# Placement of the attention scratch region in SBUF: the end of the shared rotary buffers and the start of the per-mixer buffers

A Trainium2 kernel in raw Bass, reviewed for correctness before it was run.

## The reference

~~~python
import jax, jax.numpy as jnp
from jax import lax
import numpy as np
D_MODEL = 1024
BATCH = 1
SEQ = 256
DEPTH = 4
DEC_BATCH = 1
DEC_SEQ = 64
PAST_LEN = 128
CHUNK = 64
N_MIXERS = 3
N_A = (DEPTH + 2) // 3
N_B = (DEPTH + 1) // 3
N_C = DEPTH // 3
NORM_EPS = 1e-6
ROPE_THETA = 500000.0
Q_BLOCK = 128
A_HEADS = 16
A_HEAD_DIM = 64
A_KV_HEADS = 2
A_ROT = A_HEAD_DIM // 4
IDX_HEADS = 8
IDX_DIM = 64
IDX_ROT = IDX_DIM // 4
TOPK_MAX = 256
A_O_Q = A_HEADS * A_HEAD_DIM
A_O_K = A_O_Q + A_KV_HEADS * A_HEAD_DIM
A_O_V = A_O_K + A_KV_HEADS * A_HEAD_DIM
A_O_QI = A_O_V + IDX_HEADS * IDX_DIM
A_O_KI = A_O_QI + IDX_DIM
A_IN = A_O_KI + IDX_HEADS
B_HEAD_DIM = 64
B_HEADS = D_MODEL // B_HEAD_DIM
B_DECAY_LORA = 64
B_ICL_LORA = 64
B_GATE_LORA = 128
B_GN_EPS = 64e-5
C_HEADS = 16
C_NOPE = 64
C_ROPE = 32
C_V = 64
C_Q_RANK = 512
C_KV_RANK = 256
C_IN = C_Q_RANK + C_KV_RANK + C_ROPE
D_FF = 2816
CONV_W = 3
kernel_name = 'hybrid_dsa_rwkv7_mla_convffn_step'
F32 = jnp.float32
def _rmsnorm(x, g):
    xf = x.astype(F32)
    xf = xf * lax.rsqrt(jnp.mean(xf * xf, axis=-1, keepdims=True) + NORM_EPS)
    return xf.astype(x.dtype) * g
def _rope(x, pos, rot):
    half = rot // 2
    inv = ROPE_THETA ** (-jnp.arange(half, dtype=F32) / half)
    ang = pos.astype(F32)[:, None] * inv[None, :]
    shape = (ang.shape[0],) + (1,) * (x.ndim - 3) + (half,)
    cos = jnp.cos(ang).reshape(shape).astype(x.dtype)
    sin = jnp.sin(ang).reshape(shape).astype(x.dtype)
    x1 = x[..., :half]
    x2 = x[..., half:rot]
    return jnp.concatenate([x1 * cos - x2 * sin, x1 * sin + x2 * cos, x[..., rot:]], axis=-1)
def _query_blocks(fn, qs, pos):
    T = pos.shape[0]
    qb = Q_BLOCK if T % Q_BLOCK == 0 else T
    nb = T // qb
    split = lambda a: jnp.moveaxis(a.reshape((a.shape[0], nb, qb) + a.shape[2:]), 1, 0)
    out = lax.map(lambda args: fn(*args), tuple(split(a) for a in qs) + (pos.reshape(nb, qb),))
    out = jnp.moveaxis(out, 0, 1)
    return out.reshape((out.shape[0], T) + out.shape[3:])
def _chunk_limit(pos_q):
    return (pos_q // CHUNK + 1) * CHUNK
def _dsa_mixer(h, pos, past_k, past_v, past_ki, w_in, w_out):
    Bn, T, _ = h.shape
    q, k, v, qi, ki, wi = jnp.split(h @ w_in, [A_O_Q, A_O_K, A_O_V, A_O_QI, A_O_KI], axis=-1)
    q = _rope(q.reshape(Bn, T, A_HEADS, A_HEAD_DIM), pos, A_ROT)
    k = _rope(k.reshape(Bn, T, A_KV_HEADS, A_HEAD_DIM), pos, A_ROT)
    v = v.reshape(Bn, T, A_KV_HEADS, A_HEAD_DIM)
    qi = _rope(qi.reshape(Bn, T, IDX_HEADS, IDX_DIM), pos, IDX_ROT)
    ki = _rope(ki, pos, IDX_ROT)
    k_all = jnp.concatenate([past_k, k], axis=1)
    v_all = jnp.concatenate([past_v, v], axis=1)
    ki_all = jnp.concatenate([past_ki, ki], axis=1).astype(F32)
    L = k_all.shape[1]
    top = min(TOPK_MAX, L // 4)
    group = A_HEADS // A_KV_HEADS
    scale = A_HEAD_DIM ** -0.5
    iscale = (IDX_HEADS * IDX_DIM) ** -0.5
    key_pos = jnp.arange(L)
    gather = jax.vmap(lambda rows, idx: rows[idx])
    def block(qb, qib, wib, pb):
        n = pb.shape[0]
        dots = jax.nn.relu(jnp.einsum('bthd,bsd->bths', qib.astype(F32), ki_all))
        score = jnp.einsum('bth,bths->bts', wib.astype(F32), dots) * iscale
        limit = _chunk_limit(pb)
        score = jnp.where((key_pos[None, :] < limit[:, None])[None], score, -jnp.inf)
        _, sel = lax.top_k(score, top)
        valid = sel < limit[None, :, None]
        kg = gather(k_all, sel)
        vg = gather(v_all, sel)
        qg = qb.reshape(Bn, n, A_KV_HEADS, group, A_HEAD_DIM)
        logits = jnp.einsum('btkgd,btskd->btkgs', qg, kg).astype(F32) * scale
        logits = jnp.where(valid[:, :, None, None, :], logits, -jnp.inf)
        prob = jax.nn.softmax(logits, axis=-1).astype(vg.dtype)
        o = jnp.einsum('btkgs,btskd->btkgd', prob, vg)
        return o.reshape(Bn, n, A_HEADS * A_HEAD_DIM)
    o = _query_blocks(block, (q, qi, wi), pos)
    return o @ w_out, k, v, ki
def _wkv7_scan(S0, r, decay, k, v, a_vec, b_vec):
    def step(S, inp):
        rt, wt, kt, vt, at, bt = inp
        sa = jnp.einsum('bhij,bhj->bhi', S, at)
        S = S * wt[:, :, None, :] + sa[..., None] * bt[:, :, None, :] + vt[..., None] * kt[:, :, None, :]
        return S, jnp.einsum('bhij,bhj->bhi', S, rt)
    xs = tuple(jnp.moveaxis(t, 1, 0) for t in (r, decay, k, v, a_vec, b_vec))
    S, ys = lax.scan(step, S0, xs)
    return jnp.moveaxis(ys, 0, 1), S
def _rwkv7_mixer(h, shift_prev, S0, mu, w_rkv, w0, w1, w2, a0, a1, a2, g1, g2, k_k, k_a, r_k, ln_w, ln_b, w_out):
    Bn, T, D = h.shape
    h_prev = jnp.concatenate([shift_prev[:, None, :], h[:, :-1]], axis=1)
    xx = h_prev - h
    xm = h[:, :, None, :] + xx[:, :, None, :] * mu
    xr, xw, xk, xv, xa, xg = [xm[:, :, i] for i in range(6)]
    r = xr @ w_rkv[0]
    k = xk @ w_rkv[1]
    v = xv @ w_rkv[2]
    w_log = -jax.nn.softplus(-(w0 + jnp.tanh(xw @ w1) @ w2)) - 0.5
    decay = jnp.exp(-jnp.exp(w_log.astype(F32)))
    a = jax.nn.sigmoid(a0 + (xa @ a1) @ a2)
    g = jax.nn.sigmoid(xg @ g1) @ g2
    hs = lambda t: t.reshape(Bn, T, B_HEADS, B_HEAD_DIM)
    kk = hs(k * k_k).astype(F32)
    kk = kk / jnp.maximum(jnp.sqrt(jnp.sum(kk * kk, axis=-1, keepdims=True)), 1e-12)
    k = k * (1 + (a - 1) * k_a)
    a_h = hs(a).astype(F32)
    y, S = _wkv7_scan(S0.astype(F32), hs(r).astype(F32), hs(decay), hs(k).astype(F32),
                      hs(v).astype(F32), -kk, kk * a_h)
    mean = jnp.mean(y, axis=-1, keepdims=True)
    var = jnp.mean(jnp.square(y - mean), axis=-1, keepdims=True)
    y = ((y - mean) * lax.rsqrt(var + B_GN_EPS)).reshape(Bn, T, D).astype(h.dtype) * ln_w + ln_b
    bonus = jnp.sum(hs(r) * hs(k) * r_k, axis=-1, keepdims=True) * hs(v)
    y = y + bonus.reshape(Bn, T, D)
    return (y * g) @ w_out, h[:, -1], S.astype(h.dtype)
def _mla_mixer(h, pos, past_lat, past_rope, w_in, g_q, g_kv, w_uq, w_ukv, w_out):
    Bn, T, _ = h.shape
    cq, ckv, kpe = jnp.split(h @ w_in, [C_Q_RANK, C_Q_RANK + C_KV_RANK], axis=-1)
    q = (_rmsnorm(cq, g_q) @ w_uq).reshape(Bn, T, C_HEADS, C_NOPE + C_ROPE)
    q_nope = q[..., :C_NOPE]
    q_pe = _rope(q[..., C_NOPE:], pos, C_ROPE)
    lat = _rmsnorm(ckv, g_kv)
    kpe = _rope(kpe, pos, C_ROPE)
    lat_all = jnp.concatenate([past_lat, lat], axis=1)
    kpe_all = jnp.concatenate([past_rope, kpe], axis=1)
    L = lat_all.shape[1]
    kv = (lat_all @ w_ukv).reshape(Bn, L, C_HEADS, C_NOPE + C_V)
    k_nope = kv[..., :C_NOPE]
    v = kv[..., C_NOPE:]
    scale = (C_NOPE + C_ROPE) ** -0.5
    key_pos = jnp.arange(L)
    def block(qn, qp, pb):
        logits = (jnp.einsum('bthd,bshd->bhts', qn, k_nope)
                  + jnp.einsum('bthr,bsr->bhts', qp, kpe_all)).astype(F32) * scale
        adm = key_pos[None, :] < _chunk_limit(pb)[:, None]
        logits = jnp.where(adm[None, None], logits, -jnp.inf)
        prob = jax.nn.softmax(logits, axis=-1).astype(v.dtype)
        return jnp.einsum('bhts,bshd->bthd', prob, v).reshape(Bn, pb.shape[0], C_HEADS * C_V)
    o = _query_blocks(block, (q_nope, q_pe), pos)
    return o @ w_out, lat, kpe
def _conv_ffn(h, conv_prev, w_up, w_conv, b_conv, w_down):
    T = h.shape[1]
    u = h @ w_up
    u_pad = jnp.concatenate([conv_prev, u], axis=1)
    c = b_conv + sum(u_pad[:, j:j + T] * w_conv[j] for j in range(CONV_W))
    gate, val = jnp.split(c, 2, axis=-1)
    return (jax.nn.silu(gate) * val) @ w_down, u_pad[:, T:]
def _trunk(x, pos, st, w):
    new = {name: [] for name in ('a_k', 'a_v', 'a_idx', 'b_wkv', 'b_shift', 'c_lat', 'c_rope', 'ffn')}
    for i in range(DEPTH):
        j = i // N_MIXERS
        kind = i % N_MIXERS
        hn = _rmsnorm(x, w['n_mix'][i])
        if kind == 0:
            out, k, v, ki = _dsa_mixer(hn, pos, st['a_k'][j], st['a_v'][j], st['a_idx'][j],
                                       w['a_w_in'][j], w['a_w_out'][j])
            new['a_k'].append(k)
            new['a_v'].append(v)
            new['a_idx'].append(ki)
        elif kind == 1:
            out, shift, S = _rwkv7_mixer(hn, st['b_shift'][j], st['b_wkv'][j], w['b_mu'][j], w['b_w_rkv'][j],
                                         w['b_w0'][j], w['b_w1'][j], w['b_w2'][j], w['b_a0'][j], w['b_a1'][j],
                                         w['b_a2'][j], w['b_g1'][j], w['b_g2'][j], w['b_k_k'][j], w['b_k_a'][j],
                                         w['b_r_k'][j], w['b_ln_w'][j], w['b_ln_b'][j], w['b_w_out'][j])
            new['b_shift'].append(shift)
            new['b_wkv'].append(S)
        else:
            out, lat, kpe = _mla_mixer(hn, pos, st['c_lat'][j], st['c_rope'][j], w['c_w_in'][j], w['c_g_q'][j],
                                       w['c_g_kv'][j], w['c_w_uq'][j], w['c_w_ukv'][j], w['c_w_out'][j])
            new['c_lat'].append(lat)
            new['c_rope'].append(kpe)
        x = x + out
        out, cbuf = _conv_ffn(_rmsnorm(x, w['n_ffn'][i]), st['ffn'][i], w['f_w_up'][i], w['f_w_conv'][i],
                              w['f_b_conv'][i], w['f_w_down'][i])
        new['ffn'].append(cbuf)
        x = x + out
    y = _rmsnorm(x, w['n_final'])
    return y, {name: jnp.stack(rows, axis=0) for name, rows in new.items()}
def setup_inputs(seed: int = 0) -> dict:
    key = jax.random.key(seed)
    ks = list(jax.random.split(key, 48))
    def nrm(shape, scale):
        return jax.random.normal(ks.pop(), shape, F32) * scale
    def unif(shape, lo, hi):
        return jax.random.uniform(ks.pop(), shape, F32, lo, hi)
    D = D_MODEL
    F2 = 2 * D_FF
    return {
        'x_prompt': nrm((BATCH, SEQ, D), 1.0),
        'x_sample': nrm((DEC_BATCH, DEC_SEQ, D), 1.0),
        'cache_a_k': nrm((N_A, DEC_BATCH, PAST_LEN, A_KV_HEADS, A_HEAD_DIM), 1.0),
        'cache_a_v': nrm((N_A, DEC_BATCH, PAST_LEN, A_KV_HEADS, A_HEAD_DIM), 1.0),
        'cache_a_idx': nrm((N_A, DEC_BATCH, PAST_LEN, IDX_DIM), 1.0),
        'state_b_wkv': nrm((N_B, DEC_BATCH, B_HEADS, B_HEAD_DIM, B_HEAD_DIM), 0.1),
        'state_b_shift': nrm((N_B, DEC_BATCH, D), 1.0),
        'cache_c_latent': nrm((N_C, DEC_BATCH, PAST_LEN, C_KV_RANK), 1.0),
        'cache_c_rope': nrm((N_C, DEC_BATCH, PAST_LEN, C_ROPE), 1.0),
        'state_ffn_conv': nrm((DEPTH, DEC_BATCH, CONV_W - 1, F2), 1.0),
        'n_mix': 1.0 + nrm((DEPTH, D), 0.02),
        'n_ffn': 1.0 + nrm((DEPTH, D), 0.02),
        'n_final': 1.0 + nrm((D,), 0.02),
        'a_w_in': nrm((N_A, D, A_IN), D ** -0.5),
        'a_w_out': nrm((N_A, A_HEADS * A_HEAD_DIM, D), (A_HEADS * A_HEAD_DIM) ** -0.5),
        'b_mu': unif((N_B, 6, D), 0.0, 1.0),
        'b_w_rkv': nrm((N_B, 3, D, D), D ** -0.5),
        'b_w0': unif((N_B, D), -5.0, 1.0),
        'b_w1': nrm((N_B, D, B_DECAY_LORA), D ** -0.5),
        'b_w2': nrm((N_B, B_DECAY_LORA, D), 0.1 * B_DECAY_LORA ** -0.5),
        'b_a0': nrm((N_B, D), 0.1),
        'b_a1': nrm((N_B, D, B_ICL_LORA), D ** -0.5),
        'b_a2': nrm((N_B, B_ICL_LORA, D), 0.1 * B_ICL_LORA ** -0.5),
        'b_g1': nrm((N_B, D, B_GATE_LORA), D ** -0.5),
        'b_g2': nrm((N_B, B_GATE_LORA, D), B_GATE_LORA ** -0.5),
        'b_k_k': 0.85 + nrm((N_B, D), 0.02),
        'b_k_a': 1.0 + nrm((N_B, D), 0.02),
        'b_r_k': nrm((N_B, B_HEADS, B_HEAD_DIM), 0.1),
        'b_ln_w': 1.0 + nrm((N_B, D), 0.02),
        'b_ln_b': nrm((N_B, D), 0.01),
        'b_w_out': nrm((N_B, D, D), D ** -0.5),
        'c_w_in': nrm((N_C, D, C_IN), D ** -0.5),
        'c_g_q': 1.0 + nrm((N_C, C_Q_RANK), 0.02),
        'c_g_kv': 1.0 + nrm((N_C, C_KV_RANK), 0.02),
        'c_w_uq': nrm((N_C, C_Q_RANK, C_HEADS * (C_NOPE + C_ROPE)), C_Q_RANK ** -0.5),
        'c_w_ukv': nrm((N_C, C_KV_RANK, C_HEADS * (C_NOPE + C_V)), C_KV_RANK ** -0.5),
        'c_w_out': nrm((N_C, C_HEADS * C_V, D), (C_HEADS * C_V) ** -0.5),
        'f_w_up': nrm((DEPTH, D, F2), D ** -0.5),
        'f_w_conv': nrm((DEPTH, CONV_W, F2), CONV_W ** -0.5),
        'f_b_conv': nrm((DEPTH, F2), 0.01),
        'f_w_down': nrm((DEPTH, D_FF, D), D_FF ** -0.5),
    }
def reference(x_prompt, x_sample, cache_a_k, cache_a_v, cache_a_idx, state_b_wkv, state_b_shift,
              cache_c_latent, cache_c_rope, state_ffn_conv, n_mix, n_ffn, n_final, a_w_in, a_w_out,
              b_mu, b_w_rkv, b_w0, b_w1, b_w2, b_a0, b_a1, b_a2, b_g1, b_g2, b_k_k, b_k_a, b_r_k,
              b_ln_w, b_ln_b, b_w_out, c_w_in, c_g_q, c_g_kv, c_w_uq, c_w_ukv, c_w_out,
              f_w_up, f_w_conv, f_b_conv, f_w_down):
    w = dict(n_mix=n_mix, n_ffn=n_ffn, n_final=n_final, a_w_in=a_w_in, a_w_out=a_w_out,
             b_mu=b_mu, b_w_rkv=b_w_rkv, b_w0=b_w0, b_w1=b_w1, b_w2=b_w2, b_a0=b_a0, b_a1=b_a1,
             b_a2=b_a2, b_g1=b_g1, b_g2=b_g2, b_k_k=b_k_k, b_k_a=b_k_a, b_r_k=b_r_k,
             b_ln_w=b_ln_w, b_ln_b=b_ln_b, b_w_out=b_w_out, c_w_in=c_w_in, c_g_q=c_g_q,
             c_g_kv=c_g_kv, c_w_uq=c_w_uq, c_w_ukv=c_w_ukv, c_w_out=c_w_out,
             f_w_up=f_w_up, f_w_conv=f_w_conv, f_b_conv=f_b_conv, f_w_down=f_w_down)
    Bp, Tp, D = x_prompt.shape
    dt = x_prompt.dtype
    st_prompt = dict(
        a_k=jnp.zeros((N_A, Bp, 0, A_KV_HEADS, A_HEAD_DIM), dt),
        a_v=jnp.zeros((N_A, Bp, 0, A_KV_HEADS, A_HEAD_DIM), dt),
        a_idx=jnp.zeros((N_A, Bp, 0, IDX_DIM), dt),
        b_wkv=jnp.zeros((N_B, Bp, B_HEADS, B_HEAD_DIM, B_HEAD_DIM), dt),
        b_shift=jnp.zeros((N_B, Bp, D), dt),
        c_lat=jnp.zeros((N_C, Bp, 0, C_KV_RANK), dt),
        c_rope=jnp.zeros((N_C, Bp, 0, C_ROPE), dt),
        ffn=jnp.zeros((DEPTH, Bp, CONV_W - 1, 2 * D_FF), dt))
    st_sample = dict(a_k=cache_a_k, a_v=cache_a_v, a_idx=cache_a_idx, b_wkv=state_b_wkv,
                     b_shift=state_b_shift, c_lat=cache_c_latent, c_rope=cache_c_rope,
                     ffn=state_ffn_conv)
    pos_prompt = jnp.arange(Tp, dtype=jnp.int32)
    pos_sample = cache_a_k.shape[2] + jnp.arange(x_sample.shape[1], dtype=jnp.int32)
    y_prompt, sp = _trunk(x_prompt, pos_prompt, st_prompt, w)
    y_sample, ss = _trunk(x_sample, pos_sample, st_sample, w)
    return (y_prompt, y_sample,
            sp['a_k'], ss['a_k'], sp['a_v'], ss['a_v'], sp['a_idx'], ss['a_idx'],
            sp['b_wkv'], ss['b_wkv'], sp['b_shift'], ss['b_shift'],
            sp['c_lat'], ss['c_lat'], sp['c_rope'], ss['c_rope'],
            sp['ffn'], ss['ffn'])
_drawn_inputs = setup_inputs
def setup_inputs(seed=0):
    import zlib
    import numpy as np
    out = dict(_drawn_inputs(seed))
    spreads = {}
    factors = {'n_final': 2.942,
     'b_w1': 6.067,
     'b_w2': 6.168,
     'b_k_k': 3.574,
     'b_ln_w': 2.688,
     'b_ln_b': 4.655,
     'c_g_q': 7.336,
     'c_g_kv': 2.909}
    for name, (base, spread) in spreads.items():
        noise = np.random.default_rng([zlib.crc32(name.encode()), seed]).standard_normal(out[name].shape)
        drawn = base * np.exp(spread * noise) if base else spread * noise
        out[name] = __import__('jax').numpy.asarray(drawn.astype(out[name].dtype))
    for name, factor in factors.items():
        out[name] = (out[name] * factor).astype(out[name].dtype)
    return out
~~~

## The kernel before

This version failed with a data race:

~~~text
RaceCondition: Single-core race (core 0)
WRITE(KT_86) without proper synchronization with prior op WRITE(qsin_85) which is DVE instruction #29, but this WRITE is only synchronized with DVE instructions through #28.
Prior Instruction I-12755 : DVE StreamShuffle wait:S[tile_evac]>=2 out=[dt.float32@qsin_85_set+320:[[640, 128], [1, 320]]] in=[dt.float32@qraw_83_set+320:[[640, 128], [1, 320]]] mask=(8, 9, 10, 11, 12, 13, 14, 15, 0, 1, 2, 3, 4, 5, 6, 7, 16, 17, 18, 19, 20, 21, 22, 23, 24, 25, 26, 27, 28, 29, 30, 31)  update:S[swap_done]++1
Current Instruction I-772 :  PL TensorTensor wait:S[cos_done]>=1 out=[dt.float32@KT_86_set+128:[[896, 128], [1, 320]]] in=[dt.float32@qcos_84_set:[[640, 128], [1, 320]], dt.float32@qsin_85_set:[[640, 128], [1, 320]]] op=AluOpType.add  update:S[rope_done]++1
~~~

Parts that the change does not touch are left out, as marked.

~~~python
from contextlib import ExitStack
import numpy as np
import concourse.bass as bass
from concourse import mybir
F32 = mybir.dt.float32
F32R = mybir.dt.float32r
ALU = mybir.AluOpType
ACT = mybir.ActivationFunctionType
D, KD = 1024, 8
SEQ, DEC, PAST = 256, 64, 128
T = DEC + SEQ
KEYS = PAST + T
DEPTH, DFF = 4, 2816
NF = DFF // 128
TG = T + 2
EPS = 1e-6
PAIRS = 8
EARLY = 3
SLOT = 2304
CHUNK = 64
REPLACED, INVALID, OFF = -3.3e38, -2.0e38, -1e30
A_SCALE, I_SCALE, C_SCALE = 64 ** -0.5, 512 ** -0.5, 96 ** -0.5
DECAY = -float(np.exp(np.float32(-0.5)))
VECS = [("f_w_conv", 4 * 3 * 44), ("f_b_conv", 4 * 44), ("state_ffn_conv", 4 * 2 * 44), ("n_mix", 32), ("n_ffn", 32),
# ... lines 25 to 30 left out
NVEC = _n
VGROUPS = -(-NVEC // 128)
CONSTS = [("ident", 128), ("ones", 128), ("headsum", 128), ("place", 96),
# ... lines 34 to 40 left out
NCONST = _n
# ... lines 42 to 47 left out
    put("ones", np.ones((128, 128)))
    h = np.arange(128) // 64
    put("headsum", (h[:, None] == h[None, :]).astype(np.float32))
    pos = np.concatenate([PAST + np.arange(DEC), np.arange(SEQ)]).astype(np.float32)
    def tables(rot):
        half = rot // 2
        inv = np.float32(500000.0) ** (-np.arange(half, dtype=np.float32) / np.float32(half))
        ang = (pos[:, None] * inv[None, :]).astype(np.float32)
        return np.cos(ang).T, np.sin(ang).T
    def rotate(rot, base, n, m):
        p = np.zeros((n, m), np.float32)
        half = rot // 2
        for b in base:
            for i in range(half):
                p[b + i + half, b + i] = 1.0
                p[b + i, b + i + half] = 1.0
        return p
    place = np.zeros((128, 96), np.float32)
    place[96 + np.arange(32), 64 + np.arange(32)] = 1.0
    put("place", place)
    rot = rotate(32, (64,), 96, 96)
    placed = np.zeros((128, 96), np.float32)
    placed[96:128] = rot[64:96]
    put("place_rot", placed)
    cos, sin = tables(16)
    ca, sa = np.ones((128, T), np.float32), np.zeros((128, T), np.float32)
    for b in (0, 64):
        ca[b:b + 8], ca[b + 8:b + 16] = cos, cos
        sa[b:b + 8], sa[b + 8:b + 16] = -sin, sin
    put("cos_a", ca)
    put("sin_a", sa)
    cos, sin = tables(32)
    cc, sc = np.ones((96, T), np.float32), np.zeros((96, T), np.float32)
    cc[64:80], cc[80:96], sc[64:80], sc[80:96] = cos, cos, -sin, sin
    put("cos_c", cc)
    put("sin_c", sc)
    q = np.arange(128)
    in0 = np.arange(128)[None, :] < ((q // 64 + 1) * 64)[:, None]
    in1 = np.arange(256)[None, :] < (((q + 128) // 64 + 1) * 64)[:, None]
    put("valid0", np.where(in0, 0.0, INVALID))
    put("valid1", np.where(in1, 0.0, INVALID))
    put("off0", np.where(in0, 0.0, OFF))
    put("off1", np.where(in1, 0.0, OFF))
    r, s = (np.arange(128) % 64)[:, None], np.arange(64)[None, :]
    sub = (r // 16) == (s // 16)
    put("m_diag", (sub & (s < r)).astype(np.float32))
    put("m_off", (~sub & (s < r)).astype(np.float32))
    put("mt_diag", (sub & (r < s)).astype(np.float32))
    put("mt_strict", (r < s).astype(np.float32))
    put("mt_incl", (r <= s).astype(np.float32))
    put("eye", (r == s).astype(np.float32))
    keep = np.ones((128, T), np.float32)
    keep[:, ::CHUNK] = 0.0
    put("scan_keep", keep)
    put("eps", np.broadcast_to(np.array([EPS, 64e-5, 0.0], np.float32), (128, 3)))
    return c
DOWN_ORDER = [(0, 0), (1, 0), (0, 1), (1, 1)] + [(m, half) for m in range(2, KD) for half in range(2)]
SWAP_A = list(range(8, 16)) + list(range(8)) + list(range(16, 32))
SWAP_C = list(range(16, 32)) + list(range(16))
class Slab:
    def __init__(self, kind, idx, kt, w, loads, chunks):
        self.kind, self.idx, self.kt, self.w, self.loads, self.chunks = kind, idx, kt, w, loads, chunks
        self.layer = None
def vec_rows(ap):
    names = "abcdef"[:len(ap.shape)]
    flat = ap if len(ap.shape) == 1 else ap.rearrange(f"{' '.join(names)} -> ({' '.join(names)})")
    return flat.rearrange("(r q) -> r q", q=128)
UNITS = ((0, 128), (128, 384), (384, 512), (512, 768), (768, 960))
def build(nc, i_, o_):
    slabs, first_slab = [], {}
    def begin(key):
        first_slab[key] = len(slabs)
    def cols(w, c0, n, k0=0, kt=None):
        kt = kt or w.shape[0] // 128
        return w[k0 * 128:(k0 + kt) * 128, c0:c0 + n].rearrange("(k p) n -> p k n", p=128)
    def plain(kind, key, w, n_cols, width, chunks, kt):
        begin((key, kind))
        for j in range(n_cols // width):
            slabs.append(Slab(kind, j, kt, width, [(0, cols(w, j * width, width))], chunks))
    for layer in range(DEPTH):
        mixer, inst = layer % 3, layer // 3
        start = len(slabs)
        if mixer == 0:
            w = i_["a_w_in"][inst]
            begin((layer, "mix"))
            k, v, ki, wi = 1024, 1152, 1792, 1856
            slabs.append(Slab("kk", 0, 8, 264, [(0, cols(w, k, 64)), (64, cols(w, k, 64)), (128, cols(w, k + 64, 64)),
                                                (192, cols(w, k + 64, 64)), (256, cols(w, wi, 8))], 3))
            slabs.append(Slab("kiv", 0, 8, 256, [(0, cols(w, ki, 64)), (64, cols(w, ki, 64)), (128, cols(w, v, 128))], 2))
            for j in range(2):
                slabs.append(Slab("qi", j, 8, 256, [(0, cols(w, 1280 + 256 * j, 256))], 2))
            for j in range(4):
                slabs.append(Slab("q", j, 8, 256, [(0, cols(w, 256 * j, 256))], 2))
            plain("out", layer, i_["a_w_out"][inst], D, 256, 2, 8)
        elif mixer == 1:
            begin((layer, "mix"))
            for m in range(3):
                for j in range(4):
                    slabs.append(Slab("rkv", m, 8, 256, [(0, cols(i_["b_w_rkv"][inst, m], 256 * j, 256))], 2))
            plain("out", layer, i_["b_w_out"][inst], D, 256, 2, 8)
        else:
            w = i_["c_w_in"][inst]
            begin((layer, "mix"))
            for j in range(2):
                slabs.append(Slab("cq", j, 8, 256, [(0, cols(w, 256 * j, 256))], 2))
            slabs.append(Slab("ckv", 0, 8, 288, [(0, cols(w, 512, 288))], 3))
            for j in range(2):
                slabs.append(Slab("ukv", j, 2, 1024, [(0, cols(i_["c_w_ukv"][inst], 1024 * j, 1024))], 12))
            for j in range(4):
                slabs.append(Slab("uq", j, 4, 384, [(0, cols(i_["c_w_uq"][inst], 384 * j, 384))], 4))
            plain("out", layer, i_["c_w_out"][inst], D, 256, 2, 8)
        w = i_["f_w_up"][layer]
        begin((layer, "up"))
        for f in range(NF):
            slabs.append(Slab("up", f, 8, 256, [(0, cols(w, f * 128, 128)), (128, cols(w, DFF + f * 128, 128))], 2))
        w = i_["f_w_down"][layer]
        begin((layer, "down"))
        for m, half in DOWN_ORDER:
            slabs.append(Slab("down", m, 11, 128, [(0, cols(w, m * 128, 128, 11 * half, 11))], 1))
        for s in slabs[start:]:
            s.layer = layer
    N = len(slabs)
    done_after, raw_after, c, r = [], [], 0, [0, 0]
    for n, s in enumerate(slabs):
        c += s.chunks
        r[n % 2] += 16 * len(s.loads)
        done_after.append(c)
        raw_after.append(r[n % 2])
    with ExitStack() as ctx:
        base = [-(-nc.sbuf_base // 64) * 64]
        def at(name, shape, dt, offset):
            return nc.alloc_sbuf_tensor_at(name, shape, dt, offset=offset)
        def size(shape):
            b = 4
            for x in shape[1:]:
                b *= x
            return -(-b // 64) * 64
        def sb(name, shape, dt=F32):
            t = at(name, shape, dt, base[0])
            base[0] += size(shape)
            return t
        def sem(name):
            return ctx.enter_context(nc.semaphore(name))
        xT = sb("xT", [128, KD, T])
        con = sb("con", [128, NCONST])
        V = sb("V", [128, VGROUPS * 128])
        raw_at = base[0]
        raw = [sb(f"raw{j}", [128, SLOT]) for j in range(2)]
        hi = [sb(f"hi{j}", [128, SLOT], F32R) for j in range(2)]
        lo = [sb(f"lo{j}", [128, SLOT], F32R) for j in range(2)]
        x_at = base[0]
        XH = sb("XH", [128, KD, T], F32R)
        XL = sb("XL", [128, KD, T], F32R)
        sq_at = base[0]
        sq = sb("sq", [128, 2, T])
        ssq = sb("ssq", [128, T])
        rms_at = base[0]
        rms = sb("rms", [128, T])
        rstd = sb("rstd", [128, T])
        xn = sb("xn", [128, 2, T])
        uout = sb("uout", [128, 2, 128])
        over = base[0]
        limit = nc.sbuf_usable_end
        def region(start):
            pos = [start]
            def take(name, shape, dt=F32):
                t = at(name, shape, dt, pos[0])
                pos[0] += size(shape)
                assert pos[0] <= limit, (name, pos[0], limit)
                return t
            return take
        def C(name, rows=128):
            o, w = COFF[name]
            return con[0:rows, o:o + w]
        def vcol(name, j):
            return V[:, VOFF[name] + j:VOFF[name] + j + 1]
        take = region(over)
        vrows = take("vrows", [128, VGROUPS, 128])
        xin = take("xin", [128, 3, D])
        take = region(over)
        GH = take("GH", [128, NF, TG], F32R)
        GL = take("GL", [128, NF, TG], F32R)
        upad = take("upad", [128, 2, 2, TG + 2])
        conv = take("conv", [128, 2, 2, TG])
        silu = take("silu", [128, TG])
        gated = take("gated", [128, TG])
        ust = take("ust", [128, 2, 2, 2 * NF])
        take = region(over)
        OH = take("OH", [128, KD, T], F32R)
        OL = take("OL", [128, KD, T], F32R)
        QT = take("QT", [128, 2, 2, T])
        LS2 = take("LS2", [128, 2, 960])
        negmax = take("negmax", [128, 3, 8])
        sums = take("sums", [128, 3, 8])
        rsum = take("rsum", [128, 3, 8])
        PT = take("PT", [128, 1024])
        qraw = take("qraw", [128, 2, T])
        qcos = take("qcos", [128, 2, T])
        qsin = take("qsin", [128, 2, T])
        attn_end = over + 2 * size([128, KD, T]) + size([128, 2, 2, T]) + size([128, 2, 960]) + 3 * size([128, 3, 8]) + \
            size([128, 1024]) + 2 * size([128, 2, T]) + size([128, T])
        take = region(attn_end)
        KT = take("KT", [128, 2, KEYS])
        KIT = take("KIT", [128, KEYS])
        QIT = take("QIT", [128, 4, T])
        VTf = take("VTf", [128, T])
        WIf = take("WIf", [128, T])
        ck = take("ck", [128, 2, 2, 64])
        ci = take("ci", [128, 2, 64])
        Vc = take("Vc", [128, 128])
        Vt = take("Vt", [128, 3, 128])
        Ko = take("Ko", [128, 3, 128])
        KIo = take("KIo", [128, 3, 64])
        WI = take("WI", [128, 3, 8])
        relu = take("relu", [128, 2, 576])
        SC = take("SC", [128, 576])
        SW = take("SW", [128, 576])
        MK = take("MK", [128, 576])
        top8 = take("top8", [128, 3, 8])
        LS3 = take("LS3", [128, 960])
        def slot(q):
            return q % (2 if PAIRS <= q < 2 * PAIRS else 3)
        def LS(q):
            return LS3[:, :] if slot(q) == 2 else LS2[:, slot(q), :]
        QD = take("QD", [128, PAIRS, T])
        cosr = take("cosr", [128, T])
        sinr = take("sinr", [128, T])
        take = region(attn_end)
        KC = take("KC", [96, 16, KEYS])
        VC = take("VC", [128, 4, D])
        KPE = take("KPE", [96, T])
        lato = take("lato", [128, 3, 256])
        ropeo = take("ropeo", [128, 3, 96])
        take = region(over)
        CQ = take("CQ", [128, 6, T])
        LATF = take("LATF", [128, 2, KEYS])
        cr = take("cr", [128, 96])
        cl = take("cl", [128, 256])
        XHf, XLf = (t[:].rearrange("p k n -> p (k n)") for t in (XH, XL))
        LATH, LATL = (t[:, 4 * T:4 * T + 2 * KEYS].rearrange("p (k n) -> p k n", k=2) for t in (XHf, XLf))
        take = region(over)
        HN = take("HN", [128, KD, T])
        XX = take("XX", [128, KD, T])
        AR = take("AR", [128, 2, KD, T])
        MX, R = AR[:, 0, :, :], AR[:, 1, :, :]
        K = take("K", [128, KD, T])
        A = take("A", [128, KD, T])
        VV = take("VV", [128, KD, T])
        LW = take("LW", [128, KD, T])
        G = take("G", [128, KD, T])
        LT = take("LT", [128, T])
        LTg = at("LTg", [128, T], F32, rms_at)
        Dend = take("Dend", [128, KD, 5])
        onemka = take("onemka", [128, KD])
        sho = take("sho", [128, 16])
        shot = take("shot", [16, 128])
        x_take = region(x_at)
        L1 = x_take("L1", [128, KD, 256])
        L2 = x_take("L2", [128, 2, D])
        x_take = region(x_at)
        T1 = x_take("T1", [128, KD, T])
        T2 = x_take("T2", [128, KD, T])
        def chunk_parts(name, address):
            return at(name, [128, PAIRS, CHUNK], F32, address)
        OUT0 = first_slab[1, "out"] % 2
        SLOT_B, PART_B = 4 * SLOT, 2048
        early, late = raw_at + SLOT_B * OUT0, raw_at + SLOT_B * (1 - OUT0)
        MT, Md, Mo, P0 = (chunk_parts(nm, early + PART_B * z) for z, nm in enumerate(("MT", "Md", "Mo", "P0")))
        N1, N2, N3, IQT = (chunk_parts(nm, late + PART_B * z) for z, nm in enumerate(("N1", "N2", "N3", "IQT")))
        spots = [[raw_at + SLOT_B * (2 * part + (OUT0 if odd else 1 - OUT0)) for part in (1, 2)] for odd in range(2)]
        JJ = [at(f"JJ{par}", [128, 2, PAIRS, 2 * CHUNK], F32, spots[par][0]) for par in range(2)]
        KBt = [at(f"KBt{par}", [128, 2, PAIRS, CHUNK], F32, spots[par][1]) for par in range(2)]
        UV = [at(f"UV{par}", [128, 2, PAIRS, CHUNK], F32, spots[par][1] + 2 * PART_B) for par in range(2)]
        KB = at("KB", [128, PAIRS, 2 * CHUNK], F32, x_at + PART_B)
        SSi = chunk_parts("SSi", sq_at)
        RH, X1, DT, Z0, Z1 = (chunk_parts(nm, over + PART_B * z) for z, nm in enumerate(("RH", "X1", "DT", "Z0", "Z1")))
        HT = chunk_parts("HT", x_at)
        Z = [Z0, Z1]
        lw_at = over + 7 * size([128, KD, T])
        state_s, state_p, YC, YS, YN = (chunk_parts(nm, lw_at + PART_B * z)
                                        for z, nm in enumerate(("state_s", "state_p", "YC", "YS", "YN")))
        YH = at("YH", [128, KD, T], F32R, over + 3 * size([128, KD, T]))
        YL = at("YL", [128, KD, T], F32R, over + 4 * size([128, KD, T]))
        take = region(over + 9 * size([128, KD, T]) + size([128, T]) + size([128, KD, 5]) + size([128, KD]) + size([128, 16]) + size([16, 128]))
        ysum, vsum, yroot, yinv = (take(nm, [128, KD]) for nm in ("ysum", "vsum", "yroot", "yinv"))
        psum = [ctx.enter_context(nc.psum_tensor(f"bank{b}", [128, 512], F32)) for b in range(8)]
        w_raw = [sem("w_raw0"), sem("w_raw1")]
        (w_hi, w_lo, mm_done, con_in, vec_in, x_in, cache_in, stored) = map(
            sem, "w_hi w_lo mm_done con_in vec_in x_in cache_in stored".split())
        (vt_ready, v_copied, xt_ready, x_done, sq_done, ssq_done, ms_done, rms_done, xn_done) = map(
            sem, "vt_ready v_copied xt_ready x_done sq_done ssq_done ms_done rms_done xn_done".split())
        (u_evac, c2_done, hist_done, ust_done, ffn_step, silu_done, g_done, ust_turned, ust_copied) = map(
            sem, "u_evac c2_done hist_done ust_done ffn_step silu_done g_done ust_turned ust_copied".split())
        (tile_evac, perm_done, cos_done, rope_done, turned, turned_in, rows_out, dots_done, relu_done, score_done,
         mask_done, mask_copied) = map(sem, ("tile_evac perm_done cos_done rope_done turned turned_in rows_out dots_done "
                                             "relu_done score_done mask_done mask_copied").split())
        (qk_done, max_done, exp_done, prob_done, pt_turned, pt_act, pt_dve, pv_done, oh_done, ol_done) = map(
            sem, "qk_done max_done exp_done prob_done pt_turned pt_act pt_dve pv_done oh_done ol_done".split())
        rows_turned = sem("rows_turned")
        (swap_done, sin_done, dve_c, act_c, pool_c, pads_set, y_turned, y_copied, xh_done, rstd_done, u_raw, cosr_done, rows_scaled) = map(
            sem, "swap_done sin_done dve_c act_c pool_c pads_set y_turned y_copied xh_done rstd_done u_raw cosr_done rows_scaled".split())
        NORMS = [("in", 8)]
        for layer in range(DEPTH):
            if layer % 3 == 2:
                NORMS += [("cq", 4), ("ckv", 2)]
            NORMS += [("mid", 8), ("end", 8)]
        norm_base = np.cumsum([0] + [n for _, n in NORMS]).tolist()
        norm_of, k_ = {}, 1
        for layer in range(DEPTH):
            norm_of[layer, "mix"] = k_ - 1
            if layer % 3 == 2:
                norm_of[layer, "cq"], norm_of[layer, "ckv"] = k_, k_ + 1
                k_ += 2
            norm_of[layer, "ffn"] = k_
            k_ += 2
        norm_final = k_ - 1
        x_norms = [j for j, (_, n) in enumerate(NORMS) if n == 8]
        xs_of = {j: s for s, j in enumerate(x_norms)}
        class Chain:
            def __init__(self, eng, s):
                self.eng, self.s, self.n = eng, s, 0
            def __call__(self, ins):
                ins.then_inc(self.s, 1)
                self.n += 1
                self.eng.wait_ge(self.s, self.n)
        def gain(j, k):
            name, layer = j
            return vcol(name, layer * 8 + k if name != "n_final" else k)
        GAIN = {}
        for layer in range(DEPTH):
            GAIN[norm_of[layer, "mix"]] = ("n_mix", layer)
            GAIN[norm_of[layer, "ffn"]] = ("n_ffn", layer)
        GAIN[norm_final] = ("n_final", 0)
        TILES = ((0, 64), (64, 128), (192, 128))
        (mix_done, rkv_evac, lora_in, lora_mid, lora_act, lora_out, lora_evac, shift_set, shift_turned, shift_out) = map(
            sem, "mix_done rkv_evac lora_in lora_mid lora_act lora_out lora_evac shift_set shift_turned shift_out".split())
        (lw_done, cc_done, decay_done, lwp_done, prev_done, kk_raw, kk_sq, hs_done, hs_root, bonus_in, bonus_out, rec_ready) = map(
            sem, "lw_done cc_done decay_done lwp_done prev_done kk_raw kk_sq hs_done hs_root bonus_in bonus_out rec_ready".split())
        (state_in, rec_begun, rec_pe, rec_act, rec_dve, kb_done, p0_done, iqt_done, y_sq, y_var, y_root, y_normed, y_parts) = map(
            sem, "state_in rec_begun rec_pe rec_act rec_dve kb_done p0_done iqt_done y_sq y_var y_root y_normed y_parts".split())
        state_stored, gate_done = sem("state_stored"), sem("gate_done")
        (placed, cqn_done, lat_parts, mla_turned, mla_cached, kc_rope, latf_done) = map(
            sem, "placed cqn_done lat_parts mla_turned mla_cached kc_rope latf_done".split())
        CHUNKS = 5
        PREP = ("J0", "J1", "J2", "J3", "T0", "T1", "vt0", "vt1")
        PE_ORDER = [(nm, 0) for nm in ("s0", "mT", "m") + PREP]
        for c in range(CHUNKS + 1):
            inv, more, d, e = c < CHUNKS, c + 1 < CHUNKS, c - 1, c + 1
            PE_ORDER += [("m2", c)] if inv else []
            PE_ORDER += [("rhs", d)] if d == 1 else []
            PE_ORDER += [("m2T", c)] if inv else []
            PE_ORDER += [("rhs", d)] if c and d != 1 else []
            PE_ORDER += [("p2", c), ("m4", c), ("m4T", c)] if inv else []
            PE_ORDER += [("x1", d)] if c else []
            PE_ORDER += [("p4", c), ("m8", c)] if inv else []
            PE_ORDER += [("u0", d), ("u1", d)] if c else []
            PE_ORDER += [("p8", c)] if inv else []
            PE_ORDER += [("z", d), ("y", d)] if c else []
            PE_ORDER += [("qT", c), ("q", c)] if inv else []
            PE_ORDER += [("mT", e), ("m", e)] if more else []
            PE_ORDER += [("q2", c)] if inv else []
            PE_ORDER += [("zt", d)] if d in (0, CHUNKS - 1) else []
            PE_ORDER += [(nm, e) for nm in PREP[:4]] if more else []
            PE_ORDER += [("h", c)] if inv else []
            PE_ORDER += [(nm, e) for nm in PREP[4:]] if more else []
            PE_ORDER += [("yt", d)] if c else []
        ON_DVE = ("mT", "m", "J0", "J1", "J2", "J3", "p2", "p4", "p8", "h", "u1", "z", "y", "yt")
        BEGUN = {(nm, d): 2 * z + y + 1 for z, d in enumerate(d for d in range(CHUNKS) if d != 1) for y, nm in enumerate(("rhs", "y"))}
        PE_AT = {key: z + 1 for z, key in enumerate(PE_ORDER)}
        DVE_AT = {key: z + 1 for z, key in enumerate(key for key in PE_ORDER if key[0] in ON_DVE)}
        ACT_AT = {key: z + 1 for z, key in enumerate(key for key in PE_ORDER if key[0] not in ON_DVE)}
        def bank_of(name, c):
            return psum[(PE_AT[name, c] - 1) % 8]
        def bank(name, c):
            return bank_of(name, c)[:, :].rearrange("p (q n) -> p q n", q=PAIRS)
        def taken(eng, name, c):
            if name in ON_DVE:
                eng.wait_ge(rec_dve, DVE_AT[name, c])
            else:
                eng.wait_ge(rec_act, ACT_AT[name, c])
        def over_pairs(name):
            return C(name).rearrange("p (o n) -> p o n", o=1).to_broadcast([128, PAIRS, CHUNK])
        def over_rows(t):
            return t.rearrange("p (q o) -> p q o", o=1).to_broadcast([128, PAIRS, CHUNK])
        def q_bank(t):
            return t % 2 if t >= 9 else 2 * (t % 2)
        DOT_BANKS = ((0, 1), (2, 7), (3, 5), (4, 6))
        vec_loads = [0]
        STORES_AT = {}
        block = ctx.enter_context(nc.Block())
        @block.sync
        def _(sp):
            sp.dma_start(con[:, :], i_["const"]).then_inc(con_in, 16)
            xs, xp = i_["x_sample"][0], i_["x_prompt"][0]
            sp.dma_start(xin[0:64, 0, :], xs).then_inc(x_in, 16)
            sp.dma_start(xin[:, 1, :], xp[0:128]).then_inc(x_in, 16)
            sp.dma_start(xin[:, 2, :], xp[128:256]).then_inc(x_in, 16)
            def load(n, f=None, i=None):
                s = slabs[n]
                for dst, src in s.loads:
                    sp.dma_start(raw[n % 2][:, 0:s.kt * s.w].rearrange("p (k w) -> p k w", w=s.w)[:, :, dst:dst + src.shape[2]],
# ... lines 449 to 476 left out
        A_ROPE = (0, 1, 3, 5, 6, 7, 8, 9, 10, 11, 12, 13, 14, 15, 16)
# ... lines 478 to 486 left out
        CACHE_LOADS = {0: 7, 2: 7 + 2, 3: 7 + 2 + 7}
        XN = {j: 8 * z for z, j in enumerate(j for j in x_norms if j != norm_of[1, "mix"])}
        def norm_next(layer):
            return norm_of[layer + 1, "mix"] if layer + 1 < DEPTH else norm_final
        LATE = {j for j in XN if j != norm_final}
# ... lines 492 to 699 left out
        def _(pe):
# ... lines 701 to 749 left out
            def turn_probs(q):
# ... lines 751 to 754 left out
                L = LS(q)
# ... lines 756 to 899 left out
            def pe_rwkv(layer):
# ... lines 901 to 936 left out
                HALF = (slice(0, 64), slice(64, 128))
# ... lines 938 to 1955 left out
_NAMES = ["x_prompt", "x_sample", "cache_a_k", "cache_a_v", "cache_a_idx", "state_b_wkv", "state_b_shift", "cache_c_latent",
# ... lines 1957 to 1959 left out
_OUTS = [("y_prompt", (1, 256, 1024)), ("y_sample", (1, 64, 1024)), ("a_k_prompt", (2, 1, 256, 2, 64)),
# ... lines 1961 to 1965 left out
def kernel(**inputs):
# ... lines 1967 to 1970 left out
    for name in _NAMES:
        a = np.ascontiguousarray(inputs[name])
        arrays[f"in_{name}"] = a
        ins[name] = nc.dram_tensor(f"in_{name}", a.shape, F32, kind="ExternalInput").ap()
    arrays["in_const"] = constants()
    ins["const"] = nc.dram_tensor("in_const", arrays["in_const"].shape, F32, kind="ExternalInput").ap()
    for name, shape in _OUTS:
        outs[name] = nc.dram_tensor(f"out_{name}", shape, F32, kind="ExternalOutput").ap()
# ... lines 1979 to 1982 left out
~~~

## The change

The kernel places its SBUF tensors by hand. The attention buffers OH, OL, QT, LS2, the softmax statistics, PT and the rotary buffers lie first, and the buffers of each mixer that follow them start at `attn_end`. The change makes `attn_end` count `qraw`, `qcos` and `qsin` as three two-slot buffers, matching their `take` calls. KT, KC and everything after them then begin behind the last rotary slot.

~~~diff
--- before.py
+++ after.py
@@ -244,9 +244,9 @@
         qraw = take("qraw", [128, 2, T])
         qcos = take("qcos", [128, 2, T])
         qsin = take("qsin", [128, 2, T])
         attn_end = over + 2 * size([128, KD, T]) + size([128, 2, 2, T]) + size([128, 2, 960]) + 3 * size([128, 3, 8]) + \
-            size([128, 1024]) + 2 * size([128, 2, T]) + size([128, T])
+            size([128, 1024]) + 3 * size([128, 2, T])
         take = region(attn_end)
         KT = take("KT", [128, 2, KEYS])
         KIT = take("KIT", [128, KEYS])
         QIT = take("QIT", [128, 4, T])
~~~

## The check

The check is the build for the chip, then a run in the instruction-level simulator with its race detector on. The run must end, and the outputs must be finite and agree with the reference within bounds. The ways it can end:

A. it passes
B. a data race: two accesses to the same memory (SBUF, PSUM or DRAM) that nothing orders, a PSUM bank conflict among them
C. a semaphore race: a wait that different increments can meet, or an increment or clear that is not ordered with a wait and can change what the wait sees
D. deadlock or hang: instructions wait on each other for ever, whether the build finds the cycle, the simulator stops, or the run times out
E. NaN or inf turns up in an output or on the way
F. wrong values: finite, but they differ from the reference by more than the check allows
G. a read of memory that was never written or still holds another tile's data, or an access out of bounds
H. the build refuses the kernel: no space, an operand or instruction that the hardware rules do not allow, or a check of the builder such as low-precision accumulation
I. the chip stops the program with an error

## The review, before the run

**The reported race.** `qsin = take("qsin", [128, 2, T])` is 2·320·4 = 2560 bytes. The old sum counted `2 * size([128, 2, T]) + size([128, T])` for three such buffers, so it was 1280 bytes short. KT began at `qsin[:, 1, :]`. The Pool add writes KT from element 128, bytes 512 to 1791 of its row. The shuffle had written `qsin_85_set+320`, which was bytes 0 to 1279 of KT. The two overlapped, and that explains the message fully. It needs no missing semaphore: the add for tile 0 has no reason to wait for the shuffle of tile 1.

**The new sum, term by term from `over`.**
- OH and OL take 20480, QT 5120 and LS2 7680.
- negmax, sums and rsum take 3·128 = 384, and PT takes 4096.
- The rotary buffers take 7680.
- The total is 45440, which equals where the `take` sequence stops. No term is missing, and each `size` shape matches its `take`.

**Space.**
- The fixed part up to `over` is xT 10240, con at least 13376 (rebuilt from the visible `put` calls), V 5120, raw/hi/lo 55296, XH/XL 20480, and 9984 for sq through uout. That is at least about 114496.
- DSA buffers add 47360 after `attn_end`, so they end at `over` + 92800.
- MLA adds KC 28672, VC 16384, KPE 1280, lato 3072 and ropeo 1152. It ends at `over` + 96000, about 210496 in all.
- The Trainium skill's SBUF page gives about 208 KiB usable on trn2, so at most roughly 2.4 KiB remain.
- RWKV ends at `over` + 94528 and does not depend on `attn_end`.
- The `assert pos[0] <= limit` should hold unless the base already consumes more than that margin.

**New aliasing caused by the shift.** Everything after `attn_end` moves by 1280 against the FFN buffers, which also start at `over`.
- upad covers 56704 to 61888, and its slot 1 starts at 59296.
- ck moves from 57216–58240 to 58496–59520, so it now straddles both upad slots. ci and Vc move from slot 0 into slot 1.
- If the layer 3 cache loads waited only for the last use of upad slot 0, they would now race. A wait for the end of the FFN covers both slots. Those waits are in omitted code.
- Vt, Ko and KIo still fall in upad and conv. Their output DMAs must finish before the FFN writes there, as before.
- KT, KIT and the start of QIT overlap GL. Their columns for the new tokens are written from a projection of the next norm, which depends on every down-projection matmul that reads GL.
- LS3, QD, cosr and sinr lie beyond the FFN's end at 70464.
- CQ, LATF, cr and cl sit at `over` and do not move.

**Rotary pipeline.** The shuffle for tile 1 waits `tile_evac>=2` and writes slot 1, while the add for tile 0 reads slot 0. These are now disjoint. Reuse at tile t+2 needs the add of tile t to be finished before the shuffle, either directly or through the evacuation into qraw. The omitted code must supply that, and the earlier failure came too soon to exercise it.

**Values.** SWAP_A exchanges rows 0–7 with 8–15 in every 32-row group. `sa` is nonzero only at rows 0–15 and 64–79, with −sin then sin, which is the reference rotation. SWAP_C exchanges halves of the 64–95 group, matching `cc` and `sc`. Partitions 32–47 are shuffled too but multiplied by zero.

**Semaphores, PSUM and engines.** The change alters no instruction, count, bank or shape. A deadlock or semaphore fault could only be one that the earlier stop hid.

**Least trust.** The rotary slot reuse from the third tile on, and then the layer 3 cache loads against upad slot 1. The visible defect is closed exactly and the arithmetic leaves space. What remains is the chance of a second, later fault.

A 0.65, B 0.15, C 0.02, D 0.03, E 0.01, F 0.06, G 0.02, H 0.05, I 0.01

Forecast: A

## The result

The version passed the check. It also gave the right result on a Trainium2 chip.

## Why

**What decides it.** The two versions differ only in the closing terms of `attn_end`, those for the rotary buffers. The earlier one stopped at a race between a write to qsin and a write to KT. The later one passed, and also gave the right result on the chip. So the reported race came from where KT was placed, and no semaphore had to be added.

**The overlap in numbers.** Counted from `over`, OH and OL, QT, LS2, the three statistics and PT end at 37760. `qraw`, `qcos` and `qsin` are each `[128, 2, T]`, 2560 bytes a partition, so qsin covers 42880 to 45440. The old sum gave 37760 + 2·2560 + 1280 = 44160, which is exactly `qsin[:, 1, :]`. That sum would have been right only if one of the three buffers had a single slot.

**How it matches the message.** The shuffle wrote `qsin_85_set+320`, which was KT bytes 0 to 1279. The Pool add wrote `KT_86_set+128`, which is KT bytes 512 to 1791. Bytes 512 to 1279 were shared. The add was ordered behind DVE instructions only through #28, and the shuffle is #29.

**Why no order is needed now.** The add reads qcos and qsin from element 0, so it uses slot 0. The shuffle writes slot 1. With KT at 45440 the two touch no common byte. A wait of the add on the shuffle would have hidden this one race but not the shared memory. A later rotation through slot 1 would have written over `KT[:, 0, 0:320]` again, and keys still to be read there would then be wrong (not run).

**The other mixer.** `take = region(attn_end)` appears twice, so KC also began on qsin's second slot in the old layout. KC, VC and the rest move by the same 1280 bytes. The earlier run stopped before it could show whether that overlap did harm.

**Space.** The largest region behind `attn_end` is the MLA one: 28672 + 16384 + 1280 + 3072 + 1152 = 50560, ending at `over` + 96000. `assert pos[0] <= limit` sits inside every `take`, and the check includes the build, so every tensor placed by `take` fits. That assert guards only the upper end. It cannot see two tensors that overlap, which is why the old sum built.

**The shift against the FFN buffers.** upad lies at 56704 to 61888, and its second slot starts at 59296. ck moves from 57216–58240 to 58496–59520, and ci and Vc follow it into the second slot. A wait that covered only the first slot would have become a race. The run with the race detector on reported none, so the cache loads and the FFN accesses are ordered in this layout. Which wait does it is in lines not printed.

**The values.** In `sa` the rows from `b` hold −sin and the next eight hold sin. SWAP_A exchanges those two groups of eight, which gives the reference rotation. Everywhere else `sa` is zero.

**Not settled.** The text does not show which wait protects each rotary slot from the third tile on. The pass shows only that it holds in this run.

## On a chip

The simulator pass leaves open whether the waits also hold under the chip's own engine and DMA timing. The Trainium skill's page "Trainium Architecture — The Big Picture" says that the engines run in parallel and synchronise only through semaphores. Here the one reported chip run gave the right result, and nothing shown covers repeated runs.

## The review in hindsight

The forecast was right. The step that decided it was "The total is 45440, which equals where the `take` sequence stops", together with the finding that the old start of KT was `qsin[:, 1, :]`. It explained the two overlapping writes in the race message and showed that this race needed no missing semaphore. The check for new aliasing against upad was also worth making, because moving a base can create overlaps as well as remove them.

Two real flaws are small. "KT, KIT and the start of QIT overlap GL" is inexact: QIT runs from 50816 to 55936, wholly inside GL, which ends at 56704, and VTf crosses GL's end. The argument about order does not change, but VTf, and WIf at 57216 to 58496, should have been listed with upad too.

The space figure "about 210496 in all" adds `con` and V, whose lists are only partly printed. The review marks that for `con` but not for V. The margin was therefore an estimate, and the assert in `take` was the firmer ground.

## What to carry to other kernels

When a race names two tensors that should have nothing to do with each other, compute their byte ranges before adding a wait. Where a base offset is a hand-written sum beside a list of allocations, match it term by term, slot counts included; an assert on the upper limit does not find overlaps. After a base moves, redo the aliasing against every region that shares the memory, since a tensor can cross into another slot of a double buffer.
